# A change to a kernel

A Trainium2 kernel in Tile. Each change is traced through the code before it is run; then its result is given, and at the end why.

## The inputs

From the reference program:

~~~python
D_MODEL = 2048
BATCH = 1
SEQ = 256
DEPTH = 2
EPS = 1e-5
RWKV_HEAD = 64
RWKV_HEADS = D_MODEL // 2 // RWKV_HEAD
RWKV_DIM = RWKV_HEADS * RWKV_HEAD
DECAY_LORA = 64
ICLR_LORA = 64
GATE_LORA = 128
RWKV_LN_EPS = 64e-5
RWKV_PROJ = 3 * RWKV_DIM + DECAY_LORA + ICLR_LORA + GATE_LORA
RWKV_SPLITS = [RWKV_DIM, 2 * RWKV_DIM, 3 * RWKV_DIM, 3 * RWKV_DIM + DECAY_LORA,
               3 * RWKV_DIM + DECAY_LORA + ICLR_LORA]
GDN_HEAD = 128
GDN_HEADS = D_MODEL // 2 // GDN_HEAD
GDN_DIM = GDN_HEADS * GDN_HEAD
GDN_CONV = 4
GDN_CHUNK = 64
GDN_PROJ = 4 * GDN_DIM + 2 * GDN_HEADS
MIX_DIM = RWKV_DIM + GDN_DIM
PROJ_EVEN = RWKV_PROJ + GDN_PROJ
SSM_DINNER = 2 * D_MODEL
SSM_HEAD = 64
SSM_HEADS = SSM_DINNER // SSM_HEAD
SSM_GROUPS = 8
SSM_STATE = 128
SSM_CONV = 4
SSM_CHUNK = 128
SSM_CONV_DIM = SSM_DINNER + 2 * SSM_GROUPS * SSM_STATE
SSM_PROJ = SSM_DINNER + SSM_CONV_DIM + SSM_HEADS
FFN_HIDDEN = ((8 * D_MODEL + 767) // 768) * 256
~~~

The reference program's inputs, by name, type and shape:

~~~text
x: float32 [1, 256, 2048]
c: float32 [1, 2048]
ada_mix_w: float32 [2, 2048, 6144]
ada_mix_b: float32 [2, 6144]
ada_ffn_w: float32 [2, 2048, 6144]
ada_ffn_b: float32 [2, 6144]
hg_w_in: float32 [1, 2048, 7440]
hg_w_out: float32 [1, 2048, 2048]
rwkv_mu: float32 [1, 3328]
rwkv_w0: float32 [1, 1024]
rwkv_w2: float32 [1, 64, 1024]
rwkv_a0: float32 [1, 1024]
rwkv_a2: float32 [1, 64, 1024]
rwkv_g2: float32 [1, 128, 1024]
rwkv_k_k: float32 [1, 1024]
rwkv_k_a: float32 [1, 1024]
rwkv_r_k: float32 [1, 16, 64]
rwkv_ln_w: float32 [1, 1024]
rwkv_ln_b: float32 [1, 1024]
gdn_conv_w: float32 [1, 4, 3072]
gdn_a_log: float32 [1, 8]
gdn_dt_bias: float32 [1, 8]
gdn_norm_w: float32 [1, 128]
ssm_w_in: float32 [1, 2048, 10304]
ssm_conv_w: float32 [1, 4, 6144]
ssm_conv_b: float32 [1, 6144]
ssm_dt_bias: float32 [1, 64]
ssm_a_log: float32 [1, 64]
ssm_d: float32 [1, 64]
ssm_norm_w: float32 [1, 4096]
ssm_w_out: float32 [1, 4096, 2048]
ffn_w1: float32 [2, 2048, 5632]
ffn_w3: float32 [2, 2048, 5632]
ffn_w2: float32 [2, 5632, 2048]
final_norm_w: float32 [2048]
~~~

## The kernel

This version passes the check below. Parts that the changes do not touch are left out, as marked.

~~~python
import math
from contextlib import ExitStack
import numpy as np
import concourse.bass as bass
import concourse.tile as tile
from concourse import mybir
from concourse._compat import with_exitstack
F32 = mybir.dt.float32
F32R = mybir.dt.float32r
AF = mybir.ActivationFunctionType
ALU = mybir.AluOpType
AX = mybir.AxisListType
PSUM = bass.MemoryType.PSUM
DRAM = bass.MemoryType.DRAM
P = 128
T = 256
KT = 16
NH = 44
NHH = 22
EPS = 1e-5
# ... lines 21 to 38 left out
NROW = _n
_CST = [("ident", 128), ("tri", 128), ("gmask", 256), ("lvl8", 64), ("lvl16", 64), ("blk2", 64), ("ones", 64)]
CST = {}
_n = 0
for _k, _w in _CST:
# ... lines 44 to 60 stand in the diff
PARTS = 3
WORK0 = 6
WORK1 = 10
# ... lines 64 to 68 left out
QUEUE = 0.0
# ... lines 70 to 77 left out
def _constants():
# ... lines 79 to 85 left out
    for b in (8, 16):
        for q, j in enumerate(j for j in range(P) if j // b % 2 == 0):
# ... lines 88 to 95 left out
def halves(n):
    return [n] if n <= 8 else [(n + 1) // 2, n // 2]
def spans(n, m):
# ... lines 99 to 105 stand in the diff
                + spans(KT - c, KE) + spans(KT, 16 - KE))
    if phase == "in1":
        return [SLAB1] * KT + halves(KT) * (81 - SLAB1)
    if phase == "out1":
        return halves(KT) * 32
    return [SLABF] * KT + halves(KT) * (2 * NHH - SLABF) + halves(11) * 32 + halves(KT) * 2 * NHH + halves(11) * 32
def _slab(w, n):
    t = _tiles(w)
    return [t[:n, :, k].transpose(1, 0, 2) for k in range(KT)] + list(t[n:])
# ... lines 115 to 126 left out
def prepare(i):
# ... lines 128 to 142 left out
    d["rows"] = np.concatenate([
        i["gdn_a_log"][0], i["gdn_dt_bias"][0], i["ssm_a_log"][0], i["ssm_dt_bias"][0]])[None, :]
    d["cst"] = _constants()
    z = np.zeros((64, 1024), np.float32)
    lora = np.stack([
        np.concatenate([i["rwkv_w2"][0], z], 0),
        np.concatenate([z, i["rwkv_a2"][0]], 0), i["rwkv_g2"][0]], 1)
    d["lora"] = np.ascontiguousarray(lora.reshape(P, 3, 8, P).transpose(2, 0, 1, 3))
    d["crow"] = i["c"]
# ... lines 152 to 166 stand in the diff
                           if b - a <= 4 else [wo[q, :, a:b] for q in m])
    c = CUTS[-2]
    d["out0"] = _stream(sum((cut(range(KM), a, b) for a, b in zip(CUTS, CUTS[1:-1])), [])
                        + cut(range(KM, KE), 0, c) + cut(range(KE), c, KT) + cut(range(KE, 16), 0, KT), "out0")
# ... lines 171 to 175 left out
    order = [w[:, 10240:], np.zeros((2048, 64), np.float32)]
# ... lines 177 to 193 left out
class Clock:
# ... lines 195 to 203 left out
        self.free, self.wr, self.rd, self.alias, self.mark, self.dma = {}, {}, {}, {}, 0.0, 0.0
        self.last = {}
    def at(self, eng):
        return self.free.get(eng, 0.0)
    def since(self, name):
        return max(d.get(name, (0.0,))[0] for d in (self.wr, self.rd))
# ... lines 210 to 212 left out
        for _, k in list(x.ap)[1:]:
# ... lines 214 to 246 left out
                     and x.bass_ap.tensor.name.startswith("bank") for x in list(i.outs) + list(i.ins))
# ... lines 248 to 308 left out
        self.gen, self.after = gen, after
        self.ready, self.done, self.wait, self.running = 0.0, False, None, False
@with_exitstack
def trunk(ctx: ExitStack, tc: tile.TileContext, I, out):
    nc = tc.nc
    clock = Clock()
    V, S, G, PE, SP = (Ordered(tc, e, clock) for e in (nc.vector, nc.scalar, nc.gpsimd, nc.tensor, nc.sync))
    pool = lambda name, bufs=1, **k: ctx.enter_context(tc.tile_pool(name=name, bufs=bufs, **k))
    cp = pool("cp")
    wp = pool("wp")
    mp = pool("mp")
# ... lines 320 to 323 left out
    ET = mybir.EngineType
    def nm(s):
        uid[0] += 1
        return f"{s}_{uid[0]}"
    def mm(out_, lhsT, rhs, start, stop):
        PE.matmul(out_, lhsT, rhs, start=start, stop=stop)
# ... lines 330 to 335 left out
    banks = [pp_.tile([P, 512], F32, name=f"bank{q}") for q in range(8)]
    name_of = lambda t: t.name if hasattr(t, "name") else t.tensor.name
    bname = [name_of(b) for b in banks]
    busy = set()
    mine = [[]]
    def bank(keep=False, spare=SPARE):
        if keep and len(mine) == 1:
            force(lambda: len(busy) < 8 - spare)
        q = min((q for q in range(8) if q not in busy),
                key=lambda q: clock.since(bname[q]))
        busy.add(q)
# ... lines 347 to 354 stand in the diff
        c.running = True
        try:
            c.wait = next(c.gen)
        except StopIteration:
            c.done = True
            chains.remove(c)
        c.running = False
        c.ready = max(clock.mark, c.ready)
        clock.mark = m
        busy.difference_update(mine.pop())
    def blocked(c):
        return c.running or any(not a.done for a in c.after) or (c.wait is not None and not c.wait())
# ... lines 367 to 379 left out
    def spawn(gen, after=()):
        c = Chain(gen, list(after))
        c.ready = clock.at(ET.PE)
        chains.append(c)
        return c
# ... lines 385 to 391 left out
    x_in = tc.tile_pool(name="xin", bufs=1, side="right", reuse_waits="tile")
    x0 = x_in.__enter__().tile([P, KT, T], F32, name="xin")
    cst = cp.tile([P, NCST], F32, name="cst")
    prm = cp.tile([P, NPRM], F32, name="prm")
    rows = cp.tile([P, NROW], F32, name="rows")
    silc = cp.tile([P, 2048], F32, name="silc")
    SP.dma_start(silc, I["crow"].to_broadcast([P, 2048]))
# ... lines 399 to 405 stand in the diff
    h2 = (hhi, hlo)
    def K(name, n=None):
        w = dict(_CST)[name] if n is None else n
        return cst[:, CST[name]:CST[name] + w]
    zeros = cp.tile([P, 1], F32R, name="zeros")
    S.activation(zeros, cst[:, CST["blk2"] + 2:CST["blk2"] + 3], AF.Copy)
    ident, tri = K("ident"), K("tri")
    ones1 = K("ones", 64)
    gmask = cst[:, CST["tri"]:CST["tri"] + 384]
    def prc(name, j=0, n=1):
        return prm[:, COL[name] + j:COL[name] + j + n]
# ... lines 417 to 423 left out
    mod = cp.tile([P, 4, 48], F32, name="mod")
    seq, adaq = [], []
    def pieces(phase):
        r, o = [], 0
        for n in sizes(phase):
            r.append(("w", I[phase][o:o + n * P * P].rearrange("(p f) -> p f", p=P), n))
            o += n * P * P
        return r
    def plan(w, adas):
        a = [r + (e,) for r in adas for e in range(2)]
        adaq.extend(r + (len(seq) + int(DUE * i * len(w) / len(a)),) for i, r in enumerate(a))
        seq.extend(w)
    ada_of = lambda l, qs: [(l, q, n) for q in qs for n in range(16)]
# ... lines 437 to 445 stand in the diff
    plan(wf1[:88], ada_of(3, (2,)))
    plan(wf1[88:], [])
# ... lines 448 to 453 stand in the diff
    after_ada = {}
    adat = [wp.tile([P, 1024], F32, name=f"adat{q}") for q in range(ADAS)]
    aname = [name_of(t) for t in adat]
    adas = []
# ... lines 458 to 473 stand in the diff
        rfree.append(q)
        issue_raw()
    def issue_ada():
        while adaq and len(adas) < ADAS and adaq[0][4] <= st["item"] + EARLY:
            q = next(q for q in range(ADAS) if q not in [a[0] for a in adas])
            if adas and clock.since(aname[q]) > clock.at(ET.PE) + QUEUE:
                return
            adas.append((q,) + adaq.pop(0))
            load_ada(adat[q], *adas[-1][1:5])
    def ada_half(t, l, r, n, e):
        if e == 0:
            sums[l, r, n] = cp.tile([P, 1], F32, tag="adap", name=nm("adap"), bufs=6)
        pt = sums[l, r, n]
        o = mod[:, l, 16 * r + n:16 * r + n + 1] if e else pt
        V.tensor_tensor_reduce(t, t, silc[:, 1024 * e:1024 * (e + 1)], 1.0,
                               pt if e else prc("adab", 48 * l + 16 * r + n), ALU.mult, ALU.add, o)
        if e:
            if r == 1:
                V.tensor_scalar(o, o, 1.0, None, ALU.add)
            known.add((l, r, n))
# ... lines 494 to 507 left out
    def modc(l, r, n):
        while (l, r, n) not in known:
            if not adas:
                q = adaq[0][:4] + (0,)
                adaq[0] = q
                issue_ada()
            take_ada()
        return mod[:, l, 16 * r + n:16 * r + n + 1]
    def split_next():
        while st["item"] < len(seq):
            i = st["item"]
            issue_raw(i)
            force(lambda: st["raw"] > i)
            it, q = seq[i], raws[i]
# ... lines 522 to 533 stand in the diff
                n = (it[2] - st["off"] + 1) // 2
            a, b = st["off"] * P, (st["off"] + n) * P
            hi = wp.tile([P, PIECE * P], F32R, tag="whi", name=nm("whi"), bufs=PARTS)
            lo = wp.tile([P, PIECE * P], F32R, tag="wlo", name=nm("wlo"), bufs=PARTS)
            S.activation(hi[:, :b - a], rawt[q][:, a:b], AF.Copy)
            parts.append((hi, lo, n))
            st["off"] += n
            end = st["off"] == it[2]
            if end:
                st["off"] = 0
                st["item"] += 1
                raws.pop(i)
            lows.append((hi, lo, a, b, q, end))
            return
    def low_parts():
        while lows:
            hi, lo, a, b, q, end = lows.pop(0)
            V.tensor_tensor(lo[:, :b - a], rawt[q][:, a:b], hi[:, :b - a].bitcast(F32), ALU.subtract)
            if end:
                free_raw(q)
    hooks = []
    def hook(row=None):
        while len(hooks) > (row is not None):
            hooks.pop(0)()
        if row in after_ada:
            hooks.append(after_ada.pop(row))
    def prefetch():
        while len(parts) < PARTS - 1 and st["item"] < len(seq):
            split_next()
    def lin_tile(ps, act, kts, first=True, last=True):
        lin_tiles([ps], act, kts, [first], [last])
    def lin_tiles(pss, act, kts, first, last):
        kts = list(kts)
        units = [(ps, kt, f and kt == kts[0], z and kt == kts[-1])
                 for ps, f, z in zip(pss, first, last) for kt in kts]
        while units:
            hi, lo, n = next_piece()
# ... lines 571 to 574 left out
    def next_piece():
        if not parts:
            split_next()
        low_parts()
        piece = parts.pop(0)
        while len(parts) < PARTS - 2 and st["item"] < len(seq):
            split_next()
        return piece
    def products(units, hi, lo, o, act):
        ahi, alo = act
        n = len(units)
        lag = min(LAG, n)
        w = lambda t, i: t[:, (o + i) * P:(o + i + 1) * P]
        for i in range(n + lag):
            if i < n:
                ps, kt, a, z = units[i]
                PE.matmul(ps, w(hi, i), ahi[:, kt, :], start=a, stop=False)
                PE.matmul(ps, w(hi, i), alo[:, kt, :], start=False, stop=False)
            if i >= lag:
                ps, kt, a, z = units[i - lag]
                PE.matmul(ps, w(lo, i - lag), ahi[:, kt, :], start=False, stop=z)
            if i % STEP == STEP - 1 or i == n + lag - 1:
                low_parts()
                issue_raw()
                run()
                if max(clock.at(ET.DVE), clock.at(ET.Activation)) < clock.at(ET.PE) + SOON:
                    prefetch()
                fill_ada()
    def clear(b):
        PE.matmul(b, zeros.to_broadcast([P, P]), zeros.to_broadcast([P, 512]), start=True, stop=False)
    def lin_slab(ps, act, ahead):
# ... lines 606 to 619 stand in the diff
    def rpow(o, ps, n, scale, eps, expo=half_neg):
        t = mp.tile([P, 4], F32, tag="rpow", name=nm("rpow"), bufs=4)
        V.tensor_scalar(t[:, :n], ps, scale, eps, ALU.mult, ALU.add)
        G.tensor_tensor(o, t[:, :n], expo[:, :n], ALU.pow)
    def bcast_tok(rb, rst):
        for n in range(2):
            mm(rb[:, n * P:(n + 1) * P], rst[:, n:n + 1].to_broadcast([P, P]), ident, True, True)
    sqa, todo = {}, {}
    def sum_sq(sq):
        if "a" not in sqa:
            sqa["a"] = cp.tile([P, T], F32, tag="sqacc", name=nm("sqacc"), bufs=1)
            V.tensor_copy(sqa["a"], sq)
        else:
            V.tensor_tensor(sqa["a"], sqa["a"], sq, ALU.add)
    def rstd_x():
        ps = bank(True)
        for n in range(2):
            mm(ps[:, 64 * n:64 * n + 64], sqa["a"][:, n * P:(n + 1) * P], ones1, True, True)
        sqa.pop("a")
        r = cp.tile([P, 2], F32, tag="rstd", name=nm("rstd"), bufs=2)
        rpow(r, ps[:, 0:128:64], 2, 1.0 / 2048, EPS)
        release(ps)
        rb = bank(True)
        bcast_tok(rb, r)
# ... lines 644 to 662 stand in the diff
        ms = range(m, m + len(ps))
        for o, m in zip(ps, ms):
            V.scalar_tensor_tensor(x[:, m, :], o, modc(l, 2, m), x[:, m, :], ALU.mult, ALU.add)
        if nxt is None:
            return
        last = nxt[0] == 4
        for k in sorted(todo):
            if (nxt[0], 1, k) in known:
                todo.pop(k)()
        sq = [mp.tile([P, T], F32, tag="sq", name=nm("sq"), bufs=1) if last else nxt[1][:, m, :] for m in ms]
        for q, m in zip(sq, ms):
# ... lines 674 to 680 left out
    def ffn(l, x, told, tnew):
        pss = [bank(True, 2) for q in range(SLABF // 2)]
# ... lines 683 to 685 left out
        with tc.tile_pool(name=f"ffn{l}", bufs=1, reuse_waits="tile") as fp:
# ... lines 687 to 730 left out
    def fill(pool, mx, name, shape, n, zero=None):
        pool.clear()
        for q in range(n):
            pool.append(mx.tile(shape, F32, name=f"{name}{q}"))
# ... lines 735 to 759 left out
    def tri_inverse(zt, sl):
# ... lines 761 to 770 left out
        for s_ in range(7):
            sh = [64, s_ + 1, 7 - s_]
# ... lines 773 to 832 left out
    def softplus(o, v, n, w):
        a, e, s, q, p = (w.get(n) for _ in range(5))
        V.scalar_tensor_tensor(a, v, -1.0, v, ALU.mult, ALU.max)
        S.activation(e, a, AF.Exp, scale=-1.0)
# ... lines 837 to 842 left out
        for c in (13, 11, 9, 7, 5, 3):
            V.scalar_tensor_tensor(p, p, 1.0 / c, q, ALU.add, ALU.mult)
        V.scalar_tensor_tensor(p, p, 1.0, s, ALU.add, ALU.mult)
# ... lines 846 to 852 stand in the diff
        for (o, src, w, bias), c in zip(items, pads):
            y = ws.get()
            S.activation(c[:, 3:], src, AF.Copy)
            if bias is None:
                S.activation(y, src, AF.Copy, scale=w[3])
# ... lines 858 to 864 stand in the diff
                V.scalar_tensor_tensor(y, c[:, q:q + T], w[q], y, ALU.mult, ALU.add)
            yield
        for o, w, c, y in tl:
            S.activation(c[:, 3:], y, AF.Tanh, scale=0.5)
        yield
        for o, w, c, y in tl:
            V.scalar_tensor_tensor(o, c[:, 3:], 1.0, y, ALU.add, ALU.mult)
        pfree.extend(pads)
# ... lines 873 to 882 stand in the diff
            tp(o[:, c * n:(c + 1) * n], f[0:n, c * P:(c + 1) * P])
        w.put(f)
        return o
    n2 = lambda q: q.rearrange("p (n t) -> p n t", n=2)
    xg, xt = {}, {}
    def open_x(name):
        xg[name] = tc.tile_pool(name=name, bufs=1, side="right", reuse_waits="tile")
        x = xg[name].__enter__().tile([P, KT, T], F32, name=name)
        xt[name] = x
        return x
    def close_x(name):
        xg[name].__exit__(None, None, None)
    def layer0(pss):
        with tc.tile_pool(name="y0", bufs=1, reuse_waits="tile") as yp:
            ymix = yp.tile([P, KT, T], F32, name="ymix0")
            part = yp.tile([P, KE - KM, T], F32, name="part0")
            c = CUTS[-2]
            with tc.tile_pool(name="mi0", bufs=1, reuse_waits="tile") as ip, \
                    tc.tile_pool(name="mx0", bufs=1, reuse_waits="tile") as mx:
                chain_of = mixer0(ymix, mx, ip, pss)
                pss = []
                for a, b in zip(CUTS, CUTS[1:-1]):
                    partial(a, b, ymix, chain_of, pss)
                for m in range(KM, KE, 2):
                    ps = bank(True)
                    both(ps, range(c), True, [True, True])
                    S.activation(part[:, m - KM:m - KM + 2, :], n2(ps), AF.Copy)
                    release(ps)
                drain()
            x = open_x("x0")
            load_x = lambda m: SP.dma_start(x[:, m:m + 4, :], I["xT"][:, m:m + 4, :])
            for m in (0, KM):
                load_x(m)
            t = open_x("t0")
            partial(c, KT, ymix, chain_of, pss)
            for m in (4, KM + 4):
                load_x(m)
            for m in range(KM, 16, 2):
                ps = bank(True)
                both(ps, range(c if m < KE else 0, KT), True, [True, True])
                for b, q in ((pss.pop(0), m - KM), (ps, m)):
                    o = [half(b, i) for i in range(2)]
                    if KM <= q < KE:
                        z = part[:, q - KM:q - KM + 2, :]
                        V.tensor_tensor(z, z, n2(b), ALU.add)
                        o = [z[:, i, :] for i in range(2)]
                    out_tiles(0, q, o, x, (1, t))
                    release(b)
        return x
    def half(b, i):
        return b[:, i * T:(i + 1) * T]
# ... lines 934 to 941 left out
        for kt in range(a, b):
# ... lines 943 to 948 left out
    def mixer0(ymix, mx, ip, pss):
        zt = {b: ip.tile([P, 512], F32, name=f"z{b}") for b in (8, 16)}
# ... lines 951 to 965 left out
        fill(pfree, mx, "pad", [P, T + 3], PADS, lambda q: q[:, 0:3])
        fill(lfree, mx, "lora", [P, 2, P], 2)
        fill(tfree, mx, "thw", [P, 258], 1, lambda q: n2(q)[:, :, 0:1])
        pre = mx.tile([P, 26 + 16 + 8], F32, name="pre0")
        omu, hw0, ha0, hka = pre[:, :26], pre[:, 26:34], pre[:, 34:42], pre[:, 42:50]
        V.tensor_scalar(omu, prc("mu", 0, 26), -1.0, 1.0, ALU.mult, ALU.add)
        V.tensor_scalar(hw0, prc("w0", 0, 8), 0.5, None, ALU.mult)
        V.tensor_scalar(ha0, prc("a0", 0, 8), 0.5, None, ALU.mult)
        V.tensor_scalar(hka, prc("ka", 0, 8), 0.5, None, ALU.mult)
        oka = mx.tile([P, 8], F32, name="oka")
        V.tensor_scalar(oka, prc("ka", 0, 8), -0.5, 1.0, ALU.mult, ALU.add)
# ... lines 977 to 1027 stand in the diff
        return chain_of
    def shift(items):
        pads = yield from take(pfree, len(items))
        for (o, ps, muc, omu), c in zip(items, pads):
            S.activation(c[:, 3:], ps, AF.Copy, scale=prc("mu", muc))
        yield
# ... lines 1034 to 1073 stand in the diff
        mm(pa[:, 0:T], lora[:, 0, :], la, True, True)
        mm(pa[:, T:2 * T], lora[:, 1, :], la, True, True)
        th3 = n2(thw)
        S.activation(th3[:, :, 1:], n2(pa[:, 0:T]), AF.Tanh, scale=0.5, bias=hw0[:, jc])
        S.activation(ta, pa[:, T:2 * T], AF.Tanh, scale=0.5, bias=ha0[:, jc])
        V.tensor_scalar(th3[:, :, 1:], th3[:, :, 1:], 1.0, None, ALU.add)
        for n in range(2):
            V.tensor_tensor_scan(c[:, 129 * n:129 * n + 129], ones1[:, 0:1].to_broadcast([P, 129]),
                                 thw[:, 129 * n:129 * n + 129], 0.0, ALU.mult, ALU.add)
        tfree.append(thw)
        lfree.append(lora)
# ... lines 1085 to 1093 left out
        S.activation(E, cc, AF.Exp, scale=KAPPA)
# ... lines 1095 to 1106 left out
        S.activation(ta, ta, AF.Identity, scale=hka[:, jc], bias=oka[:, jc])
# ... lines 1108 to 1111 left out
        sq = k
        S.activation(sq, k, AF.Square, scale=prc("kk", j))
# ... lines 1114 to 1125 left out
        for n, src in enumerate((v[:, 0:P], v[:, P:T], B[:, 0:P], Kt[:, 0:P])):
# ... lines 1127 to 1146 left out
        U = iv.U
        RS, y = nAT[:, 0:T], nAT[:, T:2 * T]
        bv, g2, S0 = iv.Tm[:, 0:T], iv.Tm[:, T:T + P], iv.Tm[:, T + P:2 * T]
# ... lines 1150 to 1155 left out
        for n in range(2):
            ns = slice(n * P, (n + 1) * P)
            pr = bank()[:, 0:P]
# ... lines 1159 to 1170 left out
            for h in range(2):
                m = 2 * n + h
                S.activation(SA[:, 64 * h:64 * h + 64], pu[:, 64 * h:64 * h + 64], AF.Copy,
                             scale=nrn[:, m:m + 1])
# ... lines 1175 to 1185 left out
            for h in range(2):
                m = 2 * n + h
                o = lambda c: py[c, 64 * h:64 * h + 64]
                ts = slice(n * P + 64 * h, n * P + 64 * h + 64)
# ... lines 1190 to 1207 left out
        V.tensor_tensor(h4(yc), h4(yc), st_[:, 8:12].unsqueeze(2).to_broadcast([P, 4, 64]), ALU.mult)
# ... lines 1209 to 1214 left out
        S.activation(yf, ps_o[:, 0:T], AF.Identity, scale=prc("lnw", j), bias=prc("lnb", j))
        V.tensor_tensor(yf, yf, ps_o[:, T:2 * T], ALU.add)
        pg = bank()
        mm(pg[:, 0:T], g2, lg, True, True)
# ... lines 1219 to 1230 stand in the diff
        V.tensor_tensor(n2(u), p3[:, :, 8:16], rowc("gdt").unsqueeze(1).to_broadcast([P, 2, 8]), ALU.add)
        softplus(sp, u, 16, w)
        S.activation(ea, rowc("gal"), AF.Exp)
        V.scalar_tensor_tensor(n2(gg), n2(sp), -1.0, ea.unsqueeze(1).to_broadcast([P, 2, 8]),
                               ALU.mult, ALU.mult)
        yield
        ps2 = bank()
        mm(ps2[:, 0:16], tri, gg, True, True)
        V.tensor_copy(gcc, ps2[:, 0:16])
        S.activation(egc, gcc, AF.Exp)
        V.tensor_scalar(negc, egc, -1.0, None, ALU.mult)
        yield
        ps3 = bank()
        tp(ps3[0:16, 0:P], gcc)
        row = w.get(P)
        V.tensor_copy(row[0:16, :], ps3[0:16, 0:P])
        scr = dr.tile([16, P], F32, name="gscr")
        yield
        SP.dma_start(scr, row[0:16, :])
        w.end()
        lastr = t("lastr", 8)
        yield
        SP.dma_start(lastr, scr[0:8, P - 1:P].rearrange("h o -> o h").to_broadcast([P, 8]),
                     allow_slow_non_contiguous=True)
        yield
        wse = t("wse", 8)
        V.tensor_tensor(wse, lastr, gcc[:, 0:8], ALU.subtract)
        S.activation(wse, wse, AF.Exp)
# ... lines 1259 to 1268 stand in the diff
        big = sl.big[:, 0:1536].rearrange("p (i q t) -> p i q t", i=2, q=3)
        iv, = yield from take(inverses, 1)
        nAT, R, QK = iv.nAT, sl.a, sl.b
        half = lambda q, i: q[:, i * T:(i + 1) * T]
        st_ = []
        for i in range(2):
# ... lines 1275 to 1277 left out
            E = half(iv.Tm, i)
# ... lines 1279 to 1281 left out
            sq = [half(iv.U, a) for a in range(2)]
# ... lines 1283 to 1285 left out
            for n in range(2):
                S.activation(E[:, n * P:(n + 1) * P], E[:, n * P:(n + 1) * P], AF.Relu, scale=-1.0,
                             bias=gcc[:, 8 * n + h:8 * n + h + 1])
# ... lines 1289 to 1321 left out
            for n in range(2):
                S.activation(R[:, i * T + n * P:i * T + (n + 1) * P], ps_t[:, n * P:(n + 1) * P], AF.Copy,
                             scale=ivk[:, n:n + 1])
# ... lines 1325 to 1329 left out
        U = iv.U
# ... lines 1331 to 1408 left out
    def layer1(x, told):
        pss = [bank(True, 2) for q in range(4)]
# ... lines 1411 to 1413 left out
        with tc.tile_pool(name="y1", bufs=1, reuse_waits="tile") as yp:
            ymix = yp.tile([P, 32, T], F32, name="ymix1")
            with tc.tile_pool(name="mx1", bufs=1, reuse_waits="tile") as mx:
# ... lines 1417 to 1426 left out
            with tc.tile_pool(name="yo1", bufs=1, reuse_waits="tile") as fp:
# ... lines 1428 to 1436 left out
    def mixer1(ymix, mx, pss):
# ... lines 1438 to 1461 left out
        def gate_end(g):
# ... lines 1463 to 1482 left out
            rb = bank()
# ... lines 1484 to 1488 left out
        for g in range(8):
            if g >= 2:
                force(lambda: ssd[g - 2].done)
            cv = [ssd[g - 1] if g else prev]
            bc, xs = t("bc", 512, 2), t("xs", 1024, 2)
            for i2 in range(3):
                if pss:
                    ps = pss.pop(0)
                else:
                    ps = bank(True)
                    for i in range(2):
                        lin_tile(ps[:, i * T:(i + 1) * T], h2, range(KT))
                dst = xs[:, (i2 - 1) * 512:i2 * 512] if i2 else bc
                its = []
                for i in range(2):
# ... lines 1504 to 1510 stand in the diff
        force(lambda: all(c.done for c in ends[:4]))
# ... lines 1512 to 1518 stand in the diff
        V.tensor_tensor(n2(u), n2(ps[:, 0:128]), rowc("sdt").unsqueeze(1).to_broadcast([P, 2, 64]), ALU.add)
        softplus(dt, u, 128, w)
        S.activation(ea, rowc("sal"), AF.Exp)
        V.scalar_tensor_tensor(n2(a), n2(dt), -1.0, ea.unsqueeze(1).to_broadcast([P, 2, 64]),
# ... lines 1523 to 1525 left out
        ps2 = bank()
        mm(ps2[:, 0:128], tri, a, True, True)
        mm(ps2[:, 128:192], K("ones", 1).to_broadcast([P, P]), a[:, 0:64], True, True)
        V.tensor_copy(ac, ps2[:, 0:128])
# ... lines 1530 to 1538 left out
    def ssd_group(g, bT, cT, xs, pre, t, ymix, zs):
# ... lines 1540 to 1563 left out
        ps = bank()
# ... lines 1565 to 1573 left out
        for n in range(2):
            for h in range(8):
                q = n * 8 + h
                S.activation(M[:, q * P:(q + 1) * P], M[:, q * P:(q + 1) * P], AF.Relu, scale=-1.0,
                             bias=ac[:, 64 * n + 8 * g + h:64 * n + 8 * g + h + 1])
# ... lines 1579 to 1584 left out
        S.activation(state, pst, AF.Copy, scale=0.5)
# ... lines 1586 to 1596 left out
        for i2 in range(2):
            psy = bank(True)
            for i in range(2):
                for n in range(2):
# ... lines 1601 to 1606 left out
                    if n == 1:
                        for e in range(2):
                            h = 4 * i2 + 2 * i + e
                            o = psy[64 * e:64 * e + 64, i * T + P:i * T + 2 * P]
                            mm(o, state[:, h * 64:(h + 1) * 64], ce[:, h * P:(h + 1) * P], False, True)
                if i == 0:
                    yield
            for i in range(2):
                q = 2 * i2 + i
                o, y = xs[:, q * T:(q + 1) * T], ymix[:, 4 * g + q, :]
                V.scalar_tensor_tensor(o, o, sd2[:, q:q + 1], psy[:, i * T:(i + 1) * T], ALU.mult, ALU.add)
# ... lines 1618 to 1645 stand in the diff
    rb = rstd_x()
    for q in range(4):
        o = x[:, 4 * q:4 * q + 4, :]
        V.tensor_tensor(o, o, rb[:, 0:T].unsqueeze(1).to_broadcast([P, 4, T]), ALU.mult)
        SP.dma_start(out[:, 4 * q:4 * q + 4, :], o)
    close_x("x0")
def kernel(**inputs):
    import concourse.bacc as bacc
    from concourse.bass_utils import run_bass_kernel_spmd
# ... lines 1655 to 1663 left out
~~~

## The check

Each version is built for the chip and then run in the instruction-level simulator with its race detector on. The run must end, and the outputs must be finite and agree with the reference within bounds. A version can fail by a data race, a semaphore race, a deadlock, NaN or inf, wrong values, a read of memory that it has not written, or a refusal by the build. The simulator fills memory that was never written with NaN and refuses most reads of bytes that still belong to an earlier tile. Tile gives a tile its slot at its first write; tiles of one tag take their slots in the order in which the code first writes them, while other ready work may be reordered; a deadlock over slots is found when the kernel is built.

## Change 1, to the kernel above

~~~diff
--- before.py
+++ after.py
@@ -44,17 +44,31 @@
     CST[_k] = _n
     _n += _w
 NCST = _n
-ORDER0 = [(q[0], int(q[1:])) for q in "r0 r1 g0 r2 z0 r3 g1 r4 z1 r5 g2 r6 r7 g3 z2 z3".split()]
+ORDER0 = [(q[0], int(q[1:])) for q in "r0 r1 z0 g0 r2 r3 g1 r4 z1 r5 g2 r6 r7 g3 z2 z3".split()]
 LATENCY = 4.0
 _AT = {q: i + (0.5 if q[0] == "z" else LATENCY) for i, q in enumerate(k + str(j) for k, j in ORDER0)}
 YORDER0 = sorted(range(KT), key=lambda q: _AT[f"r{q}"] if q < 8 else max(_AT[f"g{q // 2 - 4}"], _AT[f"z{q // 2 - 4}"]))
 CUTS = [0, 9, 12, 16]
+FIRST0 = "gates v0 la lg r0 k0 r1 k1 v1 V0 Q0 K0 z0 z1".split()
+def _names0():
+    out = list(FIRST0)
+    for k, j in ORDER0:
+        if k == "r":
+            q = [f"{z}{j}" for z in "rkv"]
+        elif k == "g":
+            q = [f"{z}{h}" for h in (2 * j, 2 * j + 1) for z in "QKV"]
+        else:
+            q = [f"z{2 * j}", f"z{2 * j + 1}"]
+        out += [z for z in q if z not in out]
+    return out
+NAMES0 = _names0()
 KE = 14
 KM = 8
-SLAB0, SLAB1, SLABF = 8, 7, 8
+SLAB0, SLAB1, SLABF = len(FIRST0), 7, 8
 STEP = 1
 LAG = 4
 SOON = 1000.0
+INI = 6
 RAW = 5
 PIECE = 8
 LEAD = 2
@@ -99,7 +113,7 @@
     return [2 * n] * (m // 2) if n <= 4 else halves(n) * m
 def sizes(phase):
     if phase == "in0":
-        return [SLAB0] * KT + halves(KT) * (59 - SLAB0)
+        return halves(SLAB0) * KT + halves(KT) * (59 - SLAB0)
     if phase == "out0":
         c = CUTS[-2]
         return (sum((spans(b - a, KM) for a, b in zip(CUTS, CUTS[1:-1])), []) + spans(c, KE - KM)
@@ -152,15 +166,17 @@
     ada = np.stack([i[n][l].T for l in range(2) for n in ("ada_mix_w", "ada_ffn_w")])
     d["ada"] = np.ascontiguousarray(ada.reshape(4, 48, P, 2, 1024).transpose(0, 1, 3, 2, 4))
     w = i["hg_w_in"][0]
-    order = [w[:, 7424:7440], np.zeros((2048, P - 16), np.float32), w[:, 3072:3328]]
-    for k, j in ORDER0:
-        if k == "r":
-            order += [w[:, 1024 * q + P * j:1024 * q + P * (j + 1)] for q in range(3)]
-        elif k == "g":
-            order += [w[:, 3328 + 1024 * q + P * h:3328 + 1024 * q + P * (h + 1)]
-                      for h in (2 * j, 2 * j + 1) for q in range(3)]
+    at = {"r": 0, "k": 1024, "v": 2048, "Q": 3328, "K": 3328 + 1024, "V": 3328 + 2048, "z": 3328 + 3072}
+    order = []
+    for q in NAMES0:
+        if q == "gates":
+            order += [w[:, 7424:7440], np.zeros((2048, P - 16), np.float32)]
+        elif q in ("la", "lg"):
+            o = 3072 + P * (q == "lg")
+            order.append(w[:, o:o + P])
         else:
-            order.append(w[:, 3328 + 3072 + 256 * j:3328 + 3072 + 256 * (j + 1)])
+            o = at[q[0]] + P * int(q[1:])
+            order.append(w[:, o:o + P])
     d["in0"] = _stream(_slab(np.concatenate(order, 1), SLAB0), "in0")
     wo = _tiles(i["hg_w_out"][0])[:, :, YORDER0]
     cut = lambda m, a, b: ([np.concatenate([wo[q, :, a:b], wo[q + 1, :, a:b]], 1) for q in m[::2]]
@@ -347,8 +363,14 @@
         if not keep:
             mine[-1].append(q)
         return banks[q]
-    def release(t):
-        busy.discard(next(q for q in range(8) if banks[q] is t))
+    def release(*ts):
+        for t in ts:
+            if isinstance(t, list):
+                t[1] -= 1
+                if t[1]:
+                    continue
+                t = t[0]
+            busy.discard(next(q for q in range(8) if banks[q] is t))
     def step(c):
         mine.append([])
         m, clock.mark = clock.mark, 0.0
@@ -399,7 +421,6 @@
     S.dma_start(x0, I["xT"])
     S.dma_start(cst, I["cst"])
     S.dma_start(prm, I["prm"])
-    S.dma_start(rows, I["rows"].to_broadcast([P, NROW]))
     S.activation(silc, silc, AF.Silu)
     hhi = cp.tile([P, KT, T], F32R, name="hhi")
     hlo = cp.tile([P, KT, T], F32R, name="hlo")
@@ -437,9 +458,9 @@
     w0, wf1 = pieces("in0"), pieces("ffn1")
     for n in range(KT + 1):
         if n < KT:
-            seq.extend(("a", 0, r, n, e) for r in (1, 0) for e in range(2))
+            seq.extend(("a", 0, r, n) for r in (1, 0))
         if n > 0:
-            seq.append(w0.pop(0))
+            seq.extend(w0.pop(0) for _ in halves(SLAB0))
     plan(w0 + pieces("out0"), ada_of(0, (2,)) + ada_of(1, (1, 0)))
     plan(pieces("ffn0"), ada_of(1, (2,)) + ada_of(2, (1, 0, 2)))
     plan(pieces("in1") + pieces("out1"), ada_of(3, (1, 0)))
@@ -448,6 +469,11 @@
     rawt = [wp.tile([P, 1024], F32, name=f"raw{q}") for q in range(RAW)]
     rname = [name_of(t) for t in rawt]
     rfree = list(range(RAW))
+    ini = ExitStack()
+    inip = ini.enter_context(tc.tile_pool(name="ini", bufs=1, reuse_waits="tile"))
+    init = [inip.tile([P, 2, 1024], F32, name=f"ini{q}") for q in range(INI)]
+    iname = [name_of(t) for t in init]
+    ifree = list(range(INI))
     st = {"raw": 0, "item": 0, "off": 0}
     lows = []
     raws, parts, known, sums = {}, [], set(), {}
@@ -458,16 +484,20 @@
     def load_ada(t, l, r, n, e):
         SP.dma_start(t, I["ada"][l, 16 * r + n, e])
     def issue_raw(upto=-1):
-        while st["raw"] < len(seq) and rfree:
-            q = min(rfree, key=lambda q: clock.since(rname[q]))
-            if st["raw"] > upto and clock.since(rname[q]) > clock.at(ET.PE) + QUEUE:
+        while st["raw"] < len(seq):
+            it = seq[st["raw"]]
+            free, names = (rfree, rname) if it[0] == "w" else (ifree, iname)
+            if not free:
                 return
-            rfree.remove(q)
-            it = seq[st["raw"]]
+            q = min(free, key=lambda q: clock.since(names[q]))
+            if st["raw"] > upto and clock.since(names[q]) > clock.at(ET.PE) + QUEUE:
+                return
+            free.remove(q)
             if it[0] == "w":
                 SP.dma_start(rawt[q][:, :it[2] * P], it[1])
             else:
-                load_ada(rawt[q], *it[1:])
+                l, r, n = it[1:]
+                SP.dma_start(init[q], I["ada"][l, 16 * r + n].rearrange("e p f -> p e f"))
             raws[st["raw"]] = q
             st["raw"] += 1
     def free_raw(q):
@@ -522,12 +552,18 @@
             if it[0] == "a":
                 raws.pop(i)
                 st["item"] += 1
-                ada_half(rawt[q], *it[1:])
-                free_raw(q)
-                if it[4]:
-                    hook(it[1:4])
-                    if not after_ada:
-                        hook()
+                l, r, n = it[1:]
+                t = init[q].rearrange("p e f -> p (e f)")
+                o = mod[:, l, 16 * r + n:16 * r + n + 1]
+                V.tensor_tensor_reduce(t, t, silc, 1.0, prc("adab", 48 * l + 16 * r + n), ALU.mult, ALU.add, o)
+                if r == 1:
+                    V.tensor_scalar(o, o, 1.0, None, ALU.add)
+                known.add((l, r, n))
+                ifree.append(q)
+                issue_raw()
+                hook(it[1:4])
+                if not after_ada:
+                    hook()
                 continue
             n = min(PIECE, it[2] - st["off"])
             if 0 < it[2] - st["off"] - n < PIECE // 2:
@@ -606,14 +642,17 @@
         last = {name_of(p): i for i, p in enumerate(ps)}
         for q in last:
             clear(banks[bname.index(q)])
+        n = LEAD + 1
         for kt in range(KT):
-            for k in range(LEAD + 1 if kt == 0 else 1):
-                k = kt + LEAD if kt else k
-                if k < KT:
-                    ahead(k)
-            hi, lo, n = next_piece()
-            products([(p, kt, False, kt == KT - 1 and last[name_of(p)] == i) for i, p in enumerate(ps)],
-                     hi, lo, 0, act)
+            for k in range(n + 1) if kt == 0 else (kt + n,):
+                for i, q in enumerate((k, k - 1)):
+                    if 0 <= q < KT:
+                        ahead(q, i)
+            units = [(p, kt, False, kt == KT - 1 and last[name_of(p)] == i) for i, p in enumerate(ps)]
+            while units:
+                hi, lo, w = next_piece()
+                products(units[:w], hi, lo, 0, act)
+                del units[:w]
     def split(hi, lo, src):
         S.activation(hi, src, AF.Copy)
         V.tensor_tensor(lo, src, hi.bitcast(F32), ALU.subtract)
@@ -644,19 +683,22 @@
         return rb
     def scaled(l, t, x, kt):
         S.activation(t[:, kt, :], x[:, kt, :], AF.Copy, scale=modc(l, 1, kt))
-    def shifted(l, u, kt):
+    def shifted(l, u, kt, stage):
         sh = modc(l, 0, kt)
-        S.activation(hhi[:, kt, :], u, AF.Identity, bias=sh)
-        V.scalar_tensor_tensor(hlo[:, kt, :], u, sh, hhi[:, kt, :].bitcast(F32), ALU.add, ALU.subtract)
+        if stage == 0:
+            S.activation(hhi[:, kt, :], u, AF.Identity, bias=sh)
+        else:
+            V.scalar_tensor_tensor(hlo[:, kt, :], u, sh, hhi[:, kt, :].bitcast(F32), ALU.add, ALU.subtract)
     def norm_mod(l, t):
         rb = rstd_x()
         t = xt[t]
-        def ahead(kt):
-            if kt in todo:
-                todo.pop(kt)()
-            V.tensor_tensor(t[:, kt, :], t[:, kt, :], rb[:, :T], ALU.mult)
-            shifted(l, t[:, kt, :], kt)
-            if kt == KT - 1:
+        def ahead(kt, stage):
+            if stage == 0:
+                if kt in todo:
+                    todo.pop(kt)()
+                V.tensor_tensor(t[:, kt, :], t[:, kt, :], rb[:, :T], ALU.mult)
+            shifted(l, t[:, kt, :], kt, stage)
+            if stage and kt == KT - 1:
                 release(rb)
         return ahead
     def out_tiles(l, m, ps, x, nxt=None):
@@ -846,7 +888,7 @@
         V.tensor_scalar(p, p, 2.0, None, ALU.mult)
         V.scalar_tensor_tensor(o, v, 0.0, p, ALU.max, ALU.add)
         w.put(a, e, s, q, p)
-    def conv_silu(ps, items):
+    def conv_silu(rel, items):
         pads = yield from take(pfree, len(items))
         ws = yield from claim(len(items))
         tl = []
@@ -858,7 +900,7 @@
             else:
                 S.activation(y, src, AF.Identity, scale=w[3], bias=bias)
             tl.append((o, w, c, y))
-        release(ps)
+        release(*rel)
         yield
         for o, w, c, y in tl:
             for q in range(3):
@@ -873,10 +915,10 @@
         ws.end()
     def taps(wname, i, n):
         return [prc(wname, q * n + i) for q in range(4)]
-    def tok_major(ps, n, w):
+    def tok_major(ps, n, w, rel):
         f = w.get()
         S.activation(f[0:n, :], ps[0:n, 0:T], AF.Copy)
-        release(ps)
+        release(*rel)
         yield
         o = bank()
         for c in range(2):
@@ -977,51 +1019,49 @@
         def lin(ps):
             lin_tile(ps, h2, range(KT))
         g0 = {"done": set(), "gate": set()}
-        gates = spawn(gdn_gates(mx, pss.pop(0), g0))
-        ps = pss.pop(0)
+        def sums(*names):
+            got, rel, b, n = [], [], None, 0
+            for q in names:
+                if q in pre_:
+                    ap, share = pre_.pop(q)
+                    got.append(ap)
+                    rel.append(share)
+                    continue
+                if n % 2 == 0:
+                    b = bank(True)
+                    rel.append(b)
+                o = half(b, n % 2)
+                lin(o)
+                got.append(o)
+                n += 1
+            return got, rel
+        pre_ = pss
+        gates = spawn(gdn_gates(mx, *sums("gates"), g0))
         la = mx.tile([P, T], F32, name="la")
         lg = mx.tile([P, T], F32, name="lg")
-        low = spawn(low_rank(ps, omu, la, lg))
+        low = spawn(low_rank(*sums("la", "lg"), omu, la, lg))
         chain_of = {q: [] for q in range(KT)}
         for kind, j in ORDER0:
             if kind == "r":
                 force(lambda: lfree)
                 lora = lfree.pop(0)
                 SP.dma_start(lora, I["lora"][j, :, 0:2])
-                if pss:
-                    ps = pss.pop(0)
-                else:
-                    ps = bank(True)
-                    lin(ps[:, 0:T])
-                    lin(ps[:, T:2 * T])
-                if pss:
-                    ps2 = pss.pop(0)
-                else:
-                    ps2 = bank(True)
-                    lin(ps2[:, 0:T])
-                c = spawn(rwkv_pair(j, ps, ps2, la, lg, lora, (omu, hw0, ha0, hka, oka), mx, ip, zt,
-                                    ymix), after=[low])
+                c = spawn(rwkv_pair(j, *sums(f"r{j}", f"k{j}", f"v{j}"), la, lg, lora, (omu, hw0, ha0, hka, oka),
+                                    mx, ip, zt, ymix), after=[low])
                 ys = [j]
             elif kind == "g":
                 own = []
                 got = spawn(gdn_slot(own))
                 cv = [gates, got]
-                for i in range(2):
-                    h = 2 * j + i
-                    ps = bank(True)
-                    lin(ps[:, 0:T])
-                    lin(ps[:, T:2 * T])
-                    cv.append(spawn(gdn_conv(ps, own, i, [(0, T, 8 + h), (1, 0, h)]), after=[got]))
-                    ps2 = bank(True)
-                    lin(ps2[:, 0:T])
-                    cv.append(spawn(gdn_conv(ps2, own, i, [(2, 0, 16 + h)]), after=[got]))
+                for h in (2 * j, 2 * j + 1):
+                    (q, k), rel = sums(f"Q{h}", f"K{h}")
+                    cv.append(spawn(gdn_conv(own, h % 2, [(0, k, 8 + h), (1, q, h)], rel), after=[got]))
+                    (v,), rel = sums(f"V{h}")
+                    cv.append(spawn(gdn_conv(own, h % 2, [(2, v, 16 + h)], rel), after=[got]))
                 c = spawn(gdn_pair(j, own, g0, mx, ip, zt, ymix), after=cv)
                 ys = [8 + 2 * j, 9 + 2 * j]
             else:
-                ps = bank(True)
-                for i in range(2):
-                    lin(ps[:, i * T:(i + 1) * T])
-                c = spawn(z_gate(j, ps, g0, ymix))
+                c = spawn(z_gate(j, *sums(f"z{2 * j}", f"z{2 * j + 1}"), g0, ymix))
                 ys = [8 + 2 * j, 9 + 2 * j]
             for q in ys:
                 chain_of[q].append(c)
@@ -1034,40 +1074,38 @@
         for (o, ps, muc, omu), c in zip(items, pads):
             V.scalar_tensor_tensor(o, ps, omu[:, muc:muc + 1], c[:, 2:2 + T], ALU.mult, ALU.add)
         pfree.extend(pads)
-    def low_rank(ps, omu, la, lg):
-        yield from shift([(la, ps[:, 0:T], 24, omu), (lg, ps[:, T:2 * T], 25, omu)])
-        release(ps)
+    def low_rank(src, rel, omu, la, lg):
+        yield from shift([(la, src[0], 24, omu), (lg, src[1], 25, omu)])
+        release(*rel)
         yield
         S.activation(la[0:64, :], la[0:64, :], AF.Tanh)
         S.activation(lg, lg, AF.Tanh, scale=0.5)
         V.tensor_scalar(lg, lg, 0.5, 0.5, ALU.mult, ALU.add)
-    def z_gate(j, ps, g0, ymix):
+    def z_gate(j, src, rel, g0, ymix):
         ws = yield from claim(2)
         th = [ws.get() for _ in range(2)]
         for i in range(2):
-            S.activation(th[i], ps[:, i * T:(i + 1) * T], AF.Tanh, scale=0.5)
+            S.activation(th[i], src[i], AF.Tanh, scale=0.5)
         yield
         for i in range(2):
             h = 2 * j + i
             y = ymix[:, 8 + h, :]
             z = th[i] if h in g0["done"] else y
-            V.scalar_tensor_tensor(z, th[i], 1.0, ps[:, i * T:(i + 1) * T], ALU.add, ALU.mult)
+            V.scalar_tensor_tensor(z, th[i], 1.0, src[i], ALU.add, ALU.mult)
             if h in g0["done"]:
                 V.tensor_tensor(y, y, z, ALU.mult)
             else:
                 g0["gate"].add(h)
-        release(ps)
+        release(*rel)
         ws.end()
-    def rwkv_pair(j, ps, ps2, la, lg, lora, hp, mx, ip, zt, ymix):
+    def rwkv_pair(j, src, rel, la, lg, lora, hp, mx, ip, zt, ymix):
         omu, hw0, ha0, hka, oka = hp
         jc = slice(j, j + 1)
         sl, = yield from take(slots, 1)
         r, k, v, ta = (sl.big[:, q * T:(q + 1) * T] for q in range(4))
         cc, c = (sl.big[:, 4 * T + 258 * q:4 * T + 258 * (q + 1)] for q in range(2))
-        yield from shift([(r, ps[:, 0:T], j, omu), (k, ps[:, T:2 * T], 8 + j, omu),
-                          (v, ps2[:, 0:T], 16 + j, omu)])
-        release(ps)
-        release(ps2)
+        yield from shift([(r, src[0], j, omu), (k, src[1], 8 + j, omu), (v, src[2], 16 + j, omu)])
+        release(*rel)
         yield
         thw, = yield from take(tfree, 1)
         pa = bank()
@@ -1219,12 +1257,12 @@
         V.tensor_tensor(ymix[:, j, :], yf, pg[:, 0:T], ALU.mult)
         slots.append(sl)
         inverses.append(iv)
-    def gdn_gates(mx, pr, g0):
+    def gdn_gates(mx, src, rel, g0):
         t = lambda s, n=16: mx.tile([P, n], F32, name="gg" + s)
         beta, gg, gcc, egc, negc = t("be"), t("g"), t("gcc"), t("egc"), t("negc")
         u, sp, ea = t("u"), t("sp"), t("ea", 8)
         w = yield from claim(6)
-        ps = yield from tok_major(pr, 16, w)
+        ps = yield from tok_major(src[0], 16, w, rel)
         p3 = n2(ps[:, 0:32])
         S.activation(n2(beta), p3[:, :, 0:8], AF.Tanh, scale=0.5)
         V.tensor_scalar(beta, beta, 0.5, 0.5, ALU.mult, ALU.add)
@@ -1259,10 +1297,9 @@
         g0["g"] = beta, gcc, egc, negc, wse, scr
     def gdn_slot(own):
         own += yield from take(slots, 1)
-    def gdn_conv(ps, own, i, parts):
+    def gdn_conv(own, i, parts, rel):
         q = own[0].big[:, 0:1536].rearrange("p (i q t) -> p i q t", i=2, q=3)[:, i]
-        yield from conv_silu(ps, [(q[:, a, :], ps[:, o:o + T], taps("gcw", c, 24), None)
-                                  for a, o, c in parts])
+        yield from conv_silu(rel, [(q[:, a, :], src, taps("gcw", c, 24), None) for a, src, c in parts])
     def gdn_pair(j, own, g0, mx, ip, zt, ymix):
         beta, gcc, egc, negc, wse, scr = g0["g"]
         sl = own[0]
@@ -1504,7 +1541,7 @@
                     c = 4 * g + 2 * i2 - 2 + i if i2 else 32 + 8 * i + g
                     its.append((dst[:, i * T:(i + 1) * T], ps[:, i * T:(i + 1) * T],
                                 taps("scw", c, 48), prc("scb", c)))
-                cv.append(spawn(conv_silu(ps, its)))
+                cv.append(spawn(conv_silu([ps], its)))
             ssd.append(spawn(ssd_group(g, bc[:, 0:T], bc[:, T:2 * T], xs, pre + [scr], t, ymix, zs), after=cv))
             ends.append(spawn(gate_end(g), after=ends[g - 2:g - 1] + [ssd[g]]))
             gate(g)
@@ -1512,7 +1549,7 @@
     def ssd_steps(pr, pre, scr):
         hdt, ac, wsd = pre
         w = yield from claim(9)
-        ps = yield from tok_major(pr, 64, w)
+        ps = yield from tok_major(pr, 64, w, [pr])
         u, dt, a, b = (w.get() for _ in range(4))
         row = b[:, P:T]
         ea, u, dt, a = u[:, P:P + 64], u[:, 0:P], dt[:, 0:P], a[:, 0:P]
@@ -1618,28 +1655,43 @@
                 V.tensor_tensor(y, y, o, ALU.mult)
             release(psy)
             yield
+    t0 = open_x("tin")
+    pq = bank(True)
     for kt in range(KT):
-        sq = mp.tile([P, T], F32, tag="sq", name=nm("sq"), bufs=1)
-        S.activation(sq, x0[:, kt, :], AF.Square)
-        sum_sq(sq)
-    rb0 = rstd_x()
-    t0 = open_x("tin")
+        S.activation(t0[:, kt, :], x0[:, kt, :], AF.Square)
+    for n in range(2):
+        for kt in range(KT):
+            mm(pq[:, 64 * n:64 * n + 64], t0[:, kt, n * P:(n + 1) * P], ones1, kt == 0, kt == KT - 1)
+    r0 = cp.tile([P, 2], F32, tag="rstd", name=nm("rstd"), bufs=2)
+    rpow(r0, pq[:, 0:128:64], 2, 1.0 / 2048, EPS)
+    release(pq)
+    pq = bank(True)
+    bcast_tok(pq, r0)
+    rb0 = inip.tile([P, T], F32, name="rb0")
+    S.activation(rb0, pq[:, 0:T], AF.Copy)
+    release(pq)
+    S.dma_start(rows, I["rows"].to_broadcast([P, NROW]))
+    for kt in range(KT):
+        G.tensor_tensor(x0[:, kt, :], x0[:, kt, :], rb0, ALU.mult)
     def first(kt):
         def f():
-            scaled(0, t0, x0, kt)
-            V.tensor_tensor(t0[:, kt, :], t0[:, kt, :], rb0[:, :T], ALU.mult)
+            u = t0[:, kt, :]
+            S.activation(u, x0[:, kt, :], AF.Identity, scale=modc(0, 1, kt), bias=modc(0, 0, kt))
+            S.activation(hhi[:, kt, :], u, AF.Copy)
+            G.tensor_tensor(hlo[:, kt, :], u, hhi[:, kt, :].bitcast(F32), ALU.subtract)
         return f
     for kt in range(KT):
-        after_ada[(0, 1, kt)] = first(kt)
-        after_ada[(0, 0, kt)] = (lambda kt: lambda: shifted(0, t0[:, kt, :], kt))(kt)
-    pss = [bank(True, 2) for q in range(5)]
-    lin_slab([pss[0][:, 0:T], pss[1][:, 0:T], pss[1][:, T:2 * T], pss[2][:, 0:T], pss[2][:, T:2 * T],
-              pss[3][:, 0:T], pss[4][:, 0:T], pss[4][:, T:2 * T]], h2,
-             lambda kt: None)
-    release(rb0)
+        after_ada[(0, 0, kt)] = first(kt)
+    pss, pre_ = [bank(True, 1) for q in range(SLAB0 // 2)], {}
+    for i, q in enumerate(FIRST0):
+        if i % 2 == 0:
+            share = [pss[i // 2], 2]
+        pre_[q] = (pss[i // 2][:, i % 2 * T:(i % 2 + 1) * T], share)
+    lin_slab([pre_[q][0] for q in FIRST0], h2, lambda kt, stage: None)
+    ini.close()
     close_x("tin")
     x_in.__exit__(None, None, None)
-    x = layer0(pss)
+    x = layer0(pre_)
     ffn(1, x, "t0", "t0b")
     layer1(x, "t0b")
     ffn(3, x, "t1", None)
~~~

### Trace

1. Hunks in order.
- `ORDER0`: z0 moves ahead of g0. `FIRST0` (14 names), `NAMES0`, `SLAB0 = 14`, `INI = 6`.
- `sizes("in0")`: slab rows become `halves(14) = [7, 7]`.
- `prepare`: columns follow `NAMES0`.
- `release` takes several items; a list `[bank, count]` is a shared bank.
- The `rows` DMA moves later.
- `seq`: one "a" item per (r, n), two weight pieces per kt.
- New pool `ini`, six tiles `[P, 2, 1024]` fp32, opened after `wp`'s tiles.
- `issue_raw`, `split_next`: "a" items load into `init[q]`, one 2048-wide reduce.
- `lin_slab`: two-stage `ahead`, several pieces per kt.
- `shifted`, `norm_mod`: split by stage.
- `conv_silu`, `tok_major`, `low_rank`, `z_gate`, `rwkv_pair`, `gdn_gates`, `gdn_conv`: take slices and `rel`.
- `mixer0`: local `sums`.
- Start: squares into `t0`, PE sum into `pq`, `rb0` in SBUF, GpSimd scales `x0` and writes `hlo`, seven slab banks.

2. Counts. `NAMES0`: gates, la, lg, 24 rwkv, 24 QKV, 8 z = 59, matching `59 - SLAB0`. `_slab` gives 16 rows of 14 tiles against sizes 7+7 each; `_stream` is left out. `seq` pops 2 × 16 = 32 pieces, equal to `halves(SLAB0) * KT`. Offsets: z at 3328+3072 = 6400, up to 7424, where the gates begin. Q at 3328, K at 4352; old half 0 was Q with parts `(1, 0, h)`, half 1 K with `(0, T, 8+h)`; new `(0, k, 8+h), (1, q, h)` is the same pairing.

3. Consumption order against `NAMES0` after the slab. r0, r1, z0 come wholly from `pre_`. g0: Q0, K0, V0 from `pre_`; then Q1, K1 and V1 computed, and `NAMES0` continues Q1, K1, V1. r2 computes r2, k2 into one bank and v2 into a second (`n % 2 == 0` at n = 0, 2). The last item z3 takes z6, z7. The weight stream and the calls agree.

4. Slab banks: b0 gates/v0, b1 la/lg, b2 r0/k0, b3 r1/k1, b4 v1/V0, b5 Q0/K0, b6 z0/z1. Does a second half wipe the first? `clear` is the only `start=True` per bank; units carry `False`. `last` is keyed by bank name, so `stop` sits on the odd index at kt 15. The Trainium skill, PSUM, allows this form: one flagged matmul first, the rest adding. Each share is released twice: b0 by `tok_major` and `rwkv_pair(0)`, b4 by `rwkv_pair(1)` and `gdn_conv`, b1 twice in one `release(*rel)`. A bank leaves `busy` only at count 0.

5. Bank supply. `pq` is released twice before `pss`, so `busy` is empty; `bank(True, 1)` needs `len(busy) < 7`, true at 0..6. One bank stays free. `tok_major` then takes `bank()` while b0 is still held for v0: b7 is available, and it is returned at the end of the step. Spawning needs no bank up to Q1. For Q1, `force` steps chains: `low_rank` frees b1, `gdn_conv` frees b5, `z_gate(0)` frees b6. `SPARE`, `PADS`, slot counts and `force` are left out.

6. `pq` groups. n = 0 runs kt 0..15 into columns 0:64 with start at kt 0; n = 1 starts after. Its start clears written-bits but leaves data, and group 0 is finished, so both sums are read correctly by `pq[:, 0:128:64]`. The result equals the earlier sum over features. `rpow` reads PSUM on VectorE, GpSimd touches only `t` and `r0` in SBUF.

7. GpSimd operands. `x0`, `rb0`, `u`, `hhi`, `hlo` are all SBUF; `rb0` is copied out of PSUM on ScalarE for this. In-place scaling of `x0` follows the squares by tile dependency. Does anything need raw `x0` later? `layer0` reloads `I["xT"]` into a new tile, so no. `hlo` is F32R written by GpSimd `tensor_tensor`, which is new for that engine; the Trainium skill does not say whether that output type is refused, so this stays open.

8. Is `hhi[:, kt]` written before the products of kt read it? `seq`: a(1,0), a(0,0), a(1,1), a(0,1), w0a, w0b, a(1,2), a(0,2), w1a, ... `hook(row)` with a row runs while `len(hooks) > 1`. At (0,0,0): hooks = [f0]. At (0,1,1): length 1, nothing runs. At (0,0,1): length 1, nothing runs, then f1 is appended: [f0, f1]. Next is w0a, so `split_next` returns with f0 not yet traced.

9. Follow on. `next_piece` pops w0a, then `while len(parts) < PARTS - 2`, 0 < 1, calls `split_next`. Formerly the next items were "a" items, whose hook calls drained the list. Now the next item is w0b: it is split and returned with no hook call. `products(units[:7], ...)` then emits `PE.matmul(ps, w(hi, 0), ahi[:, 0, :])` at i = 0. `prefetch()` comes only after those matmuls, inside the `STEP` branch. `ahead` is `lambda kt, stage: None`.

10. Did the passing version close this? Old list: (1,0) adds A0; (0,0) adds B0, [A0, B0]; (1,1) runs A0, [B0, A1]; (0,1) runs B0, [A1, B1]; then w0. So `hhi[:, 0]` was written before w0. With one hook per kt, f0 first runs at the hook call of (0,1,2), which lies behind w0b.

11. Could (0,1,2) be reached before the first product? With `len(parts) < PARTS - 1`, a `prefetch` fills two parts: w0a, w0b, and stops. An early prefetch would change this: `next_piece` pops w0a leaving one part, 1 < 1 is false, still no hook. `modc` is not called before the slab. Piece splitting: n = min(8, 7) = 7, remainder 0, one part per item. No printed route traces f0 before the first matmul.

12. Consequence. The first printed access to `hhi` and `hlo` is the pair of matmuls at kt 0, i 0; the writes in f0 are traced later, in the first `prefetch` or the second `next_piece`, and Tile orders them after the read. Those matmuls read bytes no instruction wrote under that name. Lines 494 to 507 (`take_ada`, `fill_ada`) and 385 to 391 are left out; `hook` and `split_next` are printed whole and decide the order. Check of `len(hooks) > (row is not None)`: `True` is 1, so [f0] stays at (0,1,1) and at (0,0,1); the count holds.

13. Later trips. Once (0,1,2) is split f0 runs; (0,0,2) leaves [f1, f2], and w1a is returned with f1 pending. f1 runs at (0,1,3), reached by the `prefetch` with parts below 2 during w0b if the clock condition holds, otherwise late again. The end, `if not after_ada: hook()`, drains at (0,0,15).

14. Remaining places. `ahead` with n = 3: kt 0 issues stage 0 for 0..3 and stage 1 for 0..2; kt issues stage 0 of kt+3 and stage 1 of kt+2; kt 13 gives stage 1 of 15, which releases `rb`. All are written ahead of use. `init[q]` is DMA-written whole before its reduce; `silc` is 2048 wide. `rows` is loaded before `gdn_gates`. `ini` adds 49 KiB until `ini.close()`, before `layer0` opens pools; the total cannot be formed from printed lines.

15. Weighing. Steps 8 to 12 show a read of `hhi[:, 0, :]` and `hlo[:, 0, :]` before any write, fixed by trace order and so present on every schedule. A refusal at build, from space, the GpSimd F32R output or a tile read before it has a slot, would come earlier but is only possible. NaN in slab banks would be the later symptom. The forecast is a read of unwritten memory at the first slab matmul.

Verdict before the run: it reads memory that it has not written, or goes out of bounds (chance of passing: 22 in 100).

### Result

The version read memory that it had not written, or went out of bounds.

~~~text
RuntimeError: Attempt to read data for sbuf tensor hhi_90 (id: 11) accessed memory that's uninitialized
~~~

## Trying a fix

Steps 8 to 13 found this: `hhi_90` is `hhi`, read at kt 0 with f0 still in `hooks`. A repair must trace f0 before the products of w0a and each later fn before the products of its pieces. Draining `hooks` at every hook call does so for all kt, leaving `seq` and the two-piece slab rows alone.

~~~diff
--- before.py
+++ after.py
@@ -590,5 +590,5 @@
     hooks = []
     def hook(row=None):
-        while len(hooks) > (row is not None):
+        while hooks:
             hooks.pop(0)()
         if row in after_ada:
~~~

f0 is appended at (0,0,0) and runs at (0,1,1), before w0a; each next one runs at the following (0,1,kt+1), and f15 in the final `hook()`. Both `modc` values are known by then. Tiles and pool sizes stay the same, and the simulator was reached, so space and the GpSimd output type passed the build. A race or wrong values hidden behind the first read remain possible, but the printed columns, counts and releases agree. Chance of passing: 80 in 100.

The patched version passed the check.

The pass confirms the traced order: every `first(kt)` now comes before its two weight pieces. The patch cures the fault; it gives up only the one entry that `hook` held back, and all of the change stays. A bare `hook()` before `split_next` cuts a weight piece would by the code mend it too (not run). The pass does not prove each hunk alone, and the patched version was not run on a chip.

## Why change 1 failed

The rule comes from the code: the matmul that reads `hhi[:, kt, :]` and `hlo[:, kt, :]` has to be traced after their writer, and Tile cannot order it after a write traced later. Before the change, two entries per kt went through `hook`, so `shifted` for kt 0 ran at (0,0,1), ahead of the first piece. By the code a chip would be harmed too (not run): stale SBUF bytes would enter the slab sums.

The trace in hindsight. The forecast was right. Steps 8 to 10 decided it, and their hook counts hold. Step 1, "opened after `wp`'s tiles": only the `raw` tiles come before it; the `adat`, `whi` and `wlo` tiles are made in `wp` later. Step 6, "GpSimd touches only `t` and `r0`": `rpow` also has it read `expo`. Neither bears on the failure. Step 9, "hook calls drained the list": each ran one entry, and two remained. Step 11, "An early prefetch would change this": it changes nothing, as the step's own count shows. Step 13, f1 "reached by the `prefetch`... during w0b": that prefetch stops at w1a, w1b, two parts; (0,1,3) lies behind w1b, so by the printed lines kt 0 to 13 are all late. The build accepted the GpSimd F32R output and the space, and the patched version passed the check with both, which settles steps 7 and 14 for the build and the simulator. Steps 2, 5 and 12 rested partly on left-out lines.

To carry over. When a change alters how many deferred callbacks are queued per loop trip, or how many items lie between the calls that run them, replay the queue by hand from the first trip. Check that the callback writing a tile is traced before the first instruction that is meant to read what it writes.
